# A change to a kernel

A Trainium2 kernel in Tile. Each change is traced through the code before it is run; then its result is given, and at the end why.

## The inputs

From the reference program:

~~~python
D_MODEL = 1024
BATCH = 1
SEQ = 2048
DEPTH = 1
N_ATTN_HEADS = 8
N_KV_HEADS = 2
HEAD_DIM = 64
ATTN_WIDTH = N_ATTN_HEADS * HEAD_DIM
N_IDX_HEADS = 4
IDX_DIM = 64
TOPK_MAX = 256
Q_BLOCK = 128
NUM_BUCKETS = 32
MAX_DISTANCE = 128
SSD_D_INNER = D_MODEL // 2
SSD_HEAD_DIM = 64
SSD_N_HEADS = SSD_D_INNER // SSD_HEAD_DIM
SSD_N_GROUPS = 2
SSD_D_STATE = 128
CONV_WIDTH = 4
CHUNK = 128
CONV_DIM = SSD_D_INNER + 2 * SSD_N_GROUPS * SSD_D_STATE
D_FF = 4 * D_MODEL
MIX_WIDTH = ATTN_WIDTH + SSD_D_INNER
EPS = 1e-6
IN_SPLIT_SIZES = (ATTN_WIDTH, N_KV_HEADS * HEAD_DIM, N_KV_HEADS * HEAD_DIM,
                  N_IDX_HEADS * IDX_DIM, IDX_DIM, N_IDX_HEADS,
                  SSD_D_INNER, CONV_DIM, SSD_N_HEADS)
IN_PROJ_DIM = (ATTN_WIDTH + 4 * N_KV_HEADS * HEAD_DIM // 2 + N_IDX_HEADS * IDX_DIM
               + IDX_DIM + N_IDX_HEADS + SSD_D_INNER + CONV_DIM + SSD_N_HEADS)
kernel_name = "hymba_dsa_ssd_hybrid_layer"
_drawn_inputs = setup_inputs
def setup_inputs(seed: int = 0) -> dict:
    key = jax.random.key(seed)
    ks = jax.random.split(key, 20)
    f32 = jnp.float32
    def gain(k, n):
        return 1.0 + 0.05 * jax.random.normal(k, (DEPTH, n), f32)
    dt0 = jnp.exp(jax.random.uniform(ks[9], (DEPTH, SSD_N_HEADS), f32)
                  * (math.log(0.1) - math.log(0.001)) + math.log(0.001))
    return {
        "x": jax.random.normal(ks[0], (BATCH, SEQ, D_MODEL), f32),
        "norm_pre_mix": gain(ks[1], D_MODEL),
        "norm_post_mix": gain(ks[2], D_MODEL),
        "norm_pre_mlp": gain(ks[3], D_MODEL),
        "norm_post_mlp": gain(ks[4], D_MODEL),
        "w_in": jax.random.normal(ks[5], (DEPTH, D_MODEL, IN_PROJ_DIM), f32) * D_MODEL ** -0.5,
        "k_idx_ln_w": gain(ks[6], IDX_DIM),
        "k_idx_ln_b": 0.02 * jax.random.normal(ks[7], (DEPTH, IDX_DIM), f32),
        "conv_w": jax.random.normal(ks[8], (DEPTH, CONV_WIDTH, CONV_DIM), f32) * CONV_WIDTH ** -0.5,
        "conv_b": 0.02 * jax.random.normal(ks[10], (DEPTH, CONV_DIM), f32),
        "dt_bias": dt0 + jnp.log(-jnp.expm1(-dt0)),
        "a_log": jnp.log(jax.random.uniform(ks[11], (DEPTH, SSD_N_HEADS), f32, 1.0, 16.0)),
        "d_skip": 1.0 + 0.1 * jax.random.normal(ks[12], (DEPTH, SSD_N_HEADS), f32),
        "ssd_norm_w": gain(ks[13], SSD_D_INNER),
        "w_out": jax.random.normal(ks[14], (DEPTH, MIX_WIDTH, D_MODEL), f32) * MIX_WIDTH ** -0.5,
        "w_mlp_up": jax.random.normal(ks[15], (DEPTH, D_MODEL, D_FF), f32) * D_MODEL ** -0.5,
        "w_mlp_down": jax.random.normal(ks[16], (DEPTH, D_FF, D_MODEL), f32) * D_FF ** -0.5,
        "rel_bias": 0.5 * jax.random.normal(ks[17], (NUM_BUCKETS, N_ATTN_HEADS), f32),
    }
def setup_inputs(seed=0):
    import zlib
    import numpy as np
    out = dict(_drawn_inputs(seed))
    spreads = {}
    factors = {'k_idx_ln_w': 3.561, 'k_idx_ln_b': 7.267, 'conv_b': 2.802}
    for name, (base, spread) in spreads.items():
        noise = np.random.default_rng([zlib.crc32(name.encode()), seed]).standard_normal(out[name].shape)
        drawn = base * np.exp(spread * noise) if base else spread * noise
        out[name] = __import__('jax').numpy.asarray(drawn.astype(out[name].dtype))
    for name, factor in factors.items():
        out[name] = (out[name] * factor).astype(out[name].dtype)
    return out
~~~

## The kernel

This version passes the check below. Parts that the changes do not touch are left out, as marked.

~~~python
import math
from contextlib import ExitStack
import concourse.bass as bass
import concourse.tile as tile
from concourse import mybir
from concourse._compat import with_exitstack
F32 = mybir.dt.float32
F32R = mybir.dt.float32r
BF16 = mybir.dt.bfloat16
I8 = mybir.dt.int8
I32 = mybir.dt.int32
U32 = mybir.dt.uint32
AF = mybir.ActivationFunctionType
OP = mybir.AluOpType
# ... lines 15 to 17 left out
P = 128
L = 2048
D = 1024
T = 512
NT = L // T
NB = T // P
KT = D // P
DFF = 4096
H = 8
DH = 64
HI = 4
TOPK = 256
# ... lines 30 to 32 left out
C_Q, C_K, C_V, C_QI, C_KI, C_WI, C_Z, C_XBC, C_DT = 0, 512, 640, 768, 1024, 1088, 1092, 1604, 2628
@with_exitstack
def hybrid_layer(ctx, tc, x, n_pre_mix, n_post_mix, n_pre_mlp, n_post_mlp, w_in, lnw, lnb, conv_w,
                 conv_b, dt_bias, a_log, d_skip, ssd_nw, w_out, w_up, w_down, rel_bias,
                 c_ident, c_flip, c_stack, c_tri, c_trineg, c_caus, c_bucket, out, dbg=None):
    nc = tc.nc
    V, S, G, PE, SP = nc.vector, nc.scalar, nc.gpsimd, nc.tensor, nc.sync
    cp = ctx.enter_context(tc.tile_pool(name="cp", bufs=1))
# ... lines 41 to 52 stand in the diff
        return t
    def tap(name, ap):
        if dbg is not None and name in dbg:
            SP.dma_start(dbg[name], ap)
    ident = const(c_ident, [P, P], "ident")
    stack = const(c_stack, [P, DH], "stack")
    tri = const(c_tri, [P, P], "tri")
    trineg = const(c_trineg, [P, P], "trineg")
    caus = const(c_caus, [P, P], "caus")
# ... lines 62 to 68 stand in the diff
    SP.dma_start(rows[8:16], n_pre_mlp.rearrange("(k p) -> k p", p=P))
    SP.dma_start(rows[16:48], conv_w.rearrange("t (m p) -> (t m) p", p=P))
    SP.dma_start(rows[48:56], conv_b.rearrange("(m p) -> m p", p=P))
# ... lines 72 to 74 left out
    pr = pt("tp")
    PE.transpose(pr[:, 0:72], rows, ident[0:72, 0:72])
    cols = cp.tile([P, 72], F32, name="cols")
# ... lines 78 to 80 left out
    dsk = cp.tile([P, 4], F32, name="dsk")
# ... lines 82 to 90 left out
    V.tensor_tensor(rb, rb, rb31, op=OP.subtract)
    bucket = tl("t2", [32, 384], name="bucket")
    SP.dma_start(bucket, c_bucket)
    pr = pt("tp")
    PE.matmul(pr[0:H, 0:384], rb, bucket, start=True, stop=True)
    line = tl("t2", [H, 384], name="line")
    V.tensor_copy(line, pr[0:H, 0:384])
    line_d = dr.tile([H, 384], F32, name="line_d")
    SP.dma_start(line_d, line)
    skew = tl("x8", [P, H, 256], name="skew")
    src = line_d[:, :]
# ... lines 102 to 113 stand in the diff
    wsc = cp.tile([P, L // P, HI], F32, name="wsc")
    tails = cp.tile([P, 8, 3], F32, name="tails")
    V.memset(tails, 0.0)
# ... lines 117 to 123 stand in the diff
        xx = tl("s1", [P, n], name="rs_x")
        V.tensor_scalar(xx, v, EPS, None, op0=OP.add)
        yi = tl("s1", [P, n], I32, name="rs_y")
        V.tensor_scalar(yi.bitcast(U32), xx.bitcast(U32), 1, None, op0=OP.logical_shift_right)
# ... lines 128 to 139 left out
        (V if how else G).tensor_tensor(dst_lo, src_f, dst_hi.bitcast(F32), op=OP.subtract)
    def load_w(aps, shape, how=None):
        r = tl("wr", shape, name="wr")
        for sl, ap in aps:
            SP.dma_start(r[sl], ap)
        hi = tl("wh", shape, F32R, name="wh")
        lo = tl("wl", shape, F32R, name="wl")
        full = tuple(slice(None) for _ in shape)
        split(hi[full], lo[full], r[full], how)
        return hi, lo
    def mm3(o, ah, al, bh, bl, first, last):
        PE.matmul(o, ah, bh, start=first, stop=False)
        PE.matmul(o, ah, bl, start=False, stop=False)
        PE.matmul(o, al, bh, start=False, stop=last)
    ALL = slice(None)
    def w_cols(w, spans):
        aps, at = [], 0
        for c0, n in spans:
# ... lines 158 to 169 left out
    def proj(w, spans, u, tag="mm"):
        hi, lo, m = w_cols(w, spans)
        p = pt(tag, "p_mm")
        for k in range(KT):
# ... lines 174 to 179 stand in the diff
        ss = tl("s1", [P, NB], name="ss")
        for j in range(2):
            SP.dma_start(xs[j], x[t0 + 2 * j * P:t0 + 2 * (j + 1) * P, :].rearrange("(b p) d -> p b d", p=P))
        blk = lambda b: xs[b // 2][:, b % 2, :]
# ... lines 184 to 186 left out
        V.tensor_scalar(ss, ss, 1.0 / D, None, op0=OP.mult)
        rsqrt(rs, ss, NB)
        for b in range(NB):
# ... lines 190 to 212 stand in the diff
        p = pt("tp", "p_tr")
        for b in range(NB):
            PE.transpose(p[:, b * P:b * P + 76], mi[:, b * P:(b + 1) * P], ident[0:76, 0:76])
# ... lines 216 to 220 left out
        V.tensor_reduce(mu, ki, axis=AX, op=OP.add)
        V.tensor_scalar(mu, mu, -1.0 / DH, None, op0=OP.mult)
        V.tensor_tensor(ki, ki, mu.unsqueeze(2).broadcast_to([P, NB, DH]), op=OP.add)
        sq = tl("t2", [P, NB, DH], name="sq")
        V.tensor_tensor(sq, ki, ki, op=OP.mult)
        var = tl("s1", [P, NB], name="var")
        V.tensor_reduce(var, sq, axis=AX, op=OP.add)
# ... lines 228 to 230 left out
        V.tensor_tensor(ki, ki, rv.unsqueeze(2).broadcast_to([P, NB, DH]), op=OP.mult)
# ... lines 232 to 236 left out
        hs = KI[0:DH, t0:t0 + T]
        S.activation(hs, kf, AF.Copy)
        V.tensor_tensor(KI[DH:P, t0:t0 + T], kf, hs.bitcast(F32), op=OP.subtract)
# ... lines 240 to 245 stand in the diff
            pg = tl("t4", [P, 2, T], F32R, name="qp")
            sc = 1.0 if m < 2 else 0.125
            S.activation(pg[:, 0, :], p, AF.Copy, scale=sc)
# ... lines 249 to 275 stand in the diff
        e = tl("s2", [P, NB, H], name="sp_e")
        V.scalar_tensor_tensor(e, xx, -1.0, xx, op0=OP.mult, op1=OP.max)
        S.activation(e, e, AF.Exp, scale=-1.0)
        r = tl("s2", [P, NB, H], name="sp_r")
        V.tensor_scalar(r, e, 2.0, None, op0=OP.add)
        V.reciprocal(r, r)
        V.tensor_tensor(e, e, r, op=OP.mult)
        s2 = tl("s2", [P, NB, H], name="sp_s")
        V.tensor_tensor(s2, e, e, op=OP.mult)
# ... lines 285 to 288 left out
        V.tensor_tensor(r, r, e, op=OP.mult)
        V.scalar_tensor_tensor(o, xx, 0.0, r, op0=OP.max, op1=OP.add)
    def ssd(t):
        cx, cbc, sz, dts = state[t]
        t0 = t * T
        adt = tl("s2", [P, NB, H], name="adt")
        V.tensor_tensor(adt, dts, nega.unsqueeze(1).broadcast_to([P, NB, H]), op=OP.mult)
        p = pt("tp", "p_cs")
        PE.matmul(p[:, 0:NB * H], tri, adt.rearrange("p b h -> p (b h)"), start=True, stop=True)
        cs = tl("s2", [P, NB, H], name="cs")
        V.tensor_copy(cs.rearrange("p b h -> p (b h)"), p[:, 0:NB * H])
        ncs = tl("s2", [P, NB, H], name="ncs")
# ... lines 301 to 307 stand in the diff
        for c in range(NB):
            i = t * NB + c
            sl = slice(c * P, (c + 1) * P)
            cb = tl("t4", [P, H, P], name="cb")
            SP.dma_start(cb, cs_d[c:c + 1].partition_broadcast(P))
            lm = tl("t4", [P, H, P], name="lm")
            V.tensor_tensor(lm, cb, trineg.unsqueeze(1).broadcast_to([P, H, P]), op=OP.add)
            dec = tl("s2", [P, H], name="dec")
            V.tensor_tensor(dec, cb[:, :, P - 1], ncs[:, c, :], op=OP.add)
            S.activation(dec, dec, AF.Exp)
            for h in range(H):
                S.activation(lm[:, h, :], lm[:, h, :], AF.Exp, bias=ncs[:, c, h:h + 1])
            S.activation(cb, cb, AF.Exp)
# ... lines 321 to 327 stand in the diff
            x3 = lambda a: a.rearrange("p (h d) -> p h d", d=DH)
            bc = lambda a: a.unsqueeze(2).broadcast_to([P, H, DH])
            V.tensor_tensor(x3(xd), x3(px), bc(dts[:, c, :]), op=OP.mult)
            xdd = tl("t2", [P, 512], name="xdd")
            G.tensor_tensor(x3(xdd), x3(xd), bc(dec), op=OP.mult)
            pb = pt("tp", "p_b")
            for g in range(2):
                PE.transpose(pb[:, g * P:(g + 1) * P], cbc[:, g, sl], ident)
            for g in range(2):
                PE.matmul(pb[:, 256 + g * P:256 + (g + 1) * P], cbc[:, g, sl], cbc[:, 2 + g, sl],
                          start=True, stop=True)
            bt = tl("t2", [P, 256], name="bt")
            S.activation(bt, pb[:, 0:256], AF.Copy)
            for g in range(2):
                hs = slice(4 * g, 4 * g + 4)
                V.tensor_tensor(lm[:, hs, :], lm[:, hs, :],
                                pb[:, 256 + g * P:256 + (g + 1) * P].unsqueeze(1).broadcast_to([P, 4, P]), op=OP.mult)
                G.tensor_tensor(cb[:, hs, :], cb[:, hs, :],
                                cbc[:, 2 + g, sl].unsqueeze(1).broadcast_to([P, 4, P]), op=OP.mult)
            yield
            py = pt("acc", "p_y")
            for h in range(H):
# ... lines 350 to 356 stand in the diff
            G.tensor_tensor(x3(st), x3(st), bc(dl), op=OP.mult)
            V.tensor_tensor(st, st, pst, op=OP.add)
            for m in range(4):
                V.scalar_tensor_tensor(cx[:, m, sl], cx[:, m, sl], dsk[:, m:m + 1], py[:, m * P:(m + 1) * P],
                                       op0=OP.mult, op1=OP.add)
            yield
        for m in range(4):
            G.tensor_tensor(cx[:, m, :], cx[:, m, :], sz[:, m, :], op=OP.mult)
        for g in range(2):
            p = pt("acc", "p_ms")
            for j in range(2):
                S.activation(sz[:, 2 * g + j, :], cx[:, 2 * g + j, :], AF.Square)
# ... lines 369 to 373 left out
            for j in range(2):
                m = 2 * g + j
                V.tensor_tensor(cx[:, m, :], cx[:, m, :], rt, op=OP.mult)
                pg = tl("t4", [P, 2, T], F32R, name="yp")
# ... lines 378 to 406 stand in the diff
                    r = tl("t2", [P, 512], name="relu")
                    S.activation(r[:, 0:w], p[:, 0:w], AF.Relu)
                    V.scalar_tensor_tensor(sc[:, j0:j0 + w], r[:, 0:w], wsc[:, i, h:h + 1], sc[:, j0:j0 + w],
                                           op0=OP.mult, op1=OP.add)
            yield
# ... lines 412 to 421 stand in the diff
            V.tensor_scalar(flag, cnt, float(2 * TOPK - n), float(1 << b), op0=OP.is_lt, op1=OP.mult)
            V.scalar_tensor_tensor(cnd, flag, (1 << (b - 1)) if b else 0, cnd, op0=OP.bitwise_xor, op1=OP.bitwise_xor)
            yield
        thr = tl("s1", [P, 1], name="thr")
        aux = tl("s1", [P, 1], name="aux")
        mag = tl("s1", [P, 1], I32, name="mag")
        V.tensor_scalar(mag, cnd, 0x7fffffff, None, op0=OP.bitwise_and)
# ... lines 429 to 443 stand in the diff
        V.scalar_tensor_tensor(eq, sc, 0.0, eq, op0=OP.is_lt, op1=OP.mult)
        V.tensor_tensor(mk, mk, eq, op=OP.add)
# ... lines 446 to 455 stand in the diff
            V.tensor_copy(mk[:, i * P:n], caus)
        else:
# ... lines 458 to 490 stand in the diff
                    V.tensor_scalar(nm, nm, -1.0, None, op0=OP.mult)
# ... lines 492 to 540 stand in the diff
            S.activation(junk_a[:, 0:D], blk(b), AF.Square, accum_out=ss[:, b:b + 1])
        V.tensor_scalar(ss, ss, 1.0 / D, None, op0=OP.mult)
        rs = tl("s1", [P, NB], name="rs")
        rsqrt(rs, ss, NB)
        wt = tl("t4", [P, D], name="wt")
        SP.dma_start(wt, w.rearrange("(o d) -> o d", o=1).partition_broadcast(P))
        for b in range(NB):
            xt = tl("t4", [P, D], name="xt")
# ... lines 549 to 559 stand in the diff
        uns = []
        for pair in range(2):
# ... lines 562 to 576 stand in the diff
                ss = tl("s1", [P, 2], name="ss2")
                for half in range(2):
                    S.activation(junk_a[:, 0:512], acc[2 * b + half], AF.Square, accum_out=ss[:, half:half + 1])
# ... lines 580 to 584 left out
                for half in range(2):
                    hs = slice(half * 512, (half + 1) * 512)
# ... lines 587 to 589 left out
                SP.dma_start(h_d[r0 + b * P:r0 + (b + 1) * P, :], h)
                S.activation(junk_a[:, 0:D], h, AF.Square, accum_out=ss[:, 1:2])
                V.tensor_scalar(ss[:, 1:2], ss[:, 1:2], 1.0 / D, None, op0=OP.mult)
# ... lines 593 to 598 stand in the diff
            for k in range(0, KT, 2):
                p = pt("tp", "p_tr")
                for j in range(2):
                    for b in range(2):
                        PE.transpose(p[:, (2 * j + b) * P:(2 * j + b + 1) * P], uns[pair][:, b, (k + j) * P:(k + j + 1) * P],
                                     ident)
                d = u2[k // 4][:, k % 4:k % 4 + 2]
# ... lines 606 to 674 stand in the diff
    import numpy as np
    eye = np.eye(P, dtype=np.float32)
# ... lines 677 to 698 left out
def kernel(**inputs):
# ... lines 700 to 703 left out
    args = [nc.dram_tensor(k, a.shape, mybir.dt.from_np(a.dtype), kind="ExternalInput").ap() for k, a in arrays.items()]
    args.append(nc.dram_tensor("out_0_dram", (L, D), F32, kind="ExternalOutput").ap())
# ... lines 706 to 709 left out
~~~

## The check

Each version is built for the chip and then run in the instruction-level simulator with its race detector on. The run must end, and the outputs must be finite and agree with the reference within bounds. A version can fail by a data race, a semaphore race, a deadlock, NaN or inf, wrong values, a read of memory that it has not written, or a refusal by the build. The simulator fills memory that was never written with NaN and refuses most reads of bytes that still belong to an earlier tile. Tile gives a tile its slot at its first write; tiles of one tag take their slots in the order in which the code first writes them, while other ready work may be reordered; a deadlock over slots is found when the kernel is built.

## Change 1, to the kernel above

~~~diff
--- before.py
+++ after.py
@@ -41,12 +41,13 @@
     sb = ctx.enter_context(tc.tile_pool(name="sb", bufs=2))
     ps = ctx.enter_context(tc.tile_pool(name="ps", bufs=2, space=PSUM))
     dr = ctx.enter_context(tc.tile_pool(name="dr", bufs=1, space=DRAM))
-    BUFS = dict(kT=2, wr=2, wh=2, wl=2, x8=5, sc=2, t4=4, t2=3, qs=2, mk=1)
+    BUFS = dict(kT=2, wr=2, wh=2, wl=2, x8=4, x8c=4, t4=3, t2=4, tq=2, qs=2, qi=1, mk=1)
+    BANKS = dict(mm=2, acc=2, ss=1, tp=2, po=1)
     def tl(tag, shape, dt=F32, name=None):
         tag = name if tag in ("s1", "s2") else tag
         return sb.tile(shape, dt, tag=tag, name=name or tag, bufs=BUFS.get(tag, 2))
     def pt(tag, name=None):
-        return ps.tile([P, 512], F32, tag=tag, name=name or tag, bufs=4 if tag == "acc" else 2)
+        return ps.tile([P, 512], F32, tag=tag, name=name or tag, bufs=BANKS[tag])
     def const(ap, shape, name, dt=F32):
         t = cp.tile(shape, dt, name=name)
         SP.dma_start(t, ap)
@@ -62,7 +63,8 @@
     ones = cp.tile([P, P], F32, name="ones")
     V.memset(ones, 1.0)
     junk_a = cp.tile([P, 2048], I8, name="junk_a")
-    junk_v = cp.tile([P, 2048], I8, name="junk_v")
+    tiny = cp.tile([P, 1], F32, name="tiny")
+    V.memset(tiny, 1.17549435e-38)
     rows = tl("t2", [72, P], name="rows")
     V.memset(rows, 0.0)
     SP.dma_start(rows[0:8], n_pre_mix.rearrange("(k p) -> k p", p=P))
@@ -102,12 +104,13 @@
     SP.dma_start(skew, bass.AP(src.tensor, src.offset, [[1, P], [384, H], [1, 256]]))
     flip = tl("t2", [P, P], name="flip")
     SP.dma_start(flip, c_flip)
-    toep = cp.tile([P, H, 256], F32, name="toep")
+    toep = tl("x8", [P, H, 256], name="toep")
+    toep_d = dr.tile([P, H, 256], F32, name="toep_d")
     for j in range(4):
         pr = pt("acc")
         PE.matmul(pr, flip, skew[:, 2 * j:2 * j + 2, :].rearrange("p h k -> p (h k)"), start=True, stop=True)
         V.tensor_copy(toep[:, 2 * j:2 * j + 2, :].rearrange("p h k -> p (h k)"), pr)
-    tap("toep", toep)
+    SP.dma_start(toep_d, toep)
     K1 = cp.tile([P, 2, L], F32R, name="K1")
     KI = cp.tile([P, L], F32R, name="KI")
     VV = cp.tile([P, L // P, 2, P], F32R, name="VV")
@@ -117,7 +120,7 @@
     st = cp.tile([P, 512], F32, name="st")
     V.memset(st, 0.0)
     q_d = dr.tile([2, 768, L], F32, name="q_d")
-    y_d = dr.tile([2, 512, L], F32, name="y_d")
+    mix_d = dr.tile([2, D, L], F32, name="mix_d")
     h_d = dr.tile([L, D], F32, name="h_d")
     m_d = dr.tile([L // P, P, L], BF16, name="m_d")
     def rsqrt(o, v, n):
@@ -174,6 +177,7 @@
             uh, ul = u[k // 4][:, k % 4, 0, :], u[k // 4][:, k % 4, 1, :]
             mm3(p[0:m], hi[:, k, :], lo[:, k, :], uh, ul, k == 0, k == KT - 1)
         return p
+    state = {}
     def in_proj(t):
         t0 = t * T
         xs = [tl("x8", [P, 2, D], name="x_in") for _ in range(2)]
@@ -190,23 +194,26 @@
             S.activation(blk(b), blk(b), AF.Copy, scale=rs[:, b:b + 1])
         u = [tl("kT", [P, 4, 2, T], F32R, name="u") for _ in range(2)]
         to_features(blk, w_pm, u)
-        p = proj(w_in, [(C_K, 128)], u)
-        for g in range(2):
-            hs = K1[0:DH, g, t0:t0 + T]
-            S.activation(hs, p[g * DH:(g + 1) * DH], AF.Copy)
-            V.tensor_tensor(K1[DH:P, g, t0:t0 + T], p[g * DH:(g + 1) * DH], hs.bitcast(F32), op=OP.subtract)
-        yield
-        p = proj(w_in, [(C_V, 128)], u)
-        vt = tl("t2", [P, T], name="vt")
-        S.activation(vt, p, AF.Copy)
-        p = pt("tp", "p_tr")
-        for b in range(NB):
-            PE.transpose(p[:, b * P:(b + 1) * P], vt[:, b * P:(b + 1) * P], ident)
-        pv = p.rearrange("p (b d) -> p b d", d=DH)
-        vv = VV[:, t * NB:(t + 1) * NB].rearrange("p b g d -> p (b g) d")
-        S.activation(vv[:, :, 0:DH], pv, AF.Copy)
-        V.tensor_tensor(vv[:, :, DH:P], pv, vv[:, :, 0:DH].bitcast(F32), op=OP.subtract)
-        yield
+        cx = tl("x8", [P, 4, T], name="cx")
+        cbc = tl("x8", [P, 4, T], name="cbc")
+        for m in range(8):
+            p = proj(w_in, [(C_XBC + m * P, 128)], u)
+            raw = tl("t4", [P, T + 4], name="raw")
+            V.tensor_copy(raw[:, 0:3], tails[:, m, :])
+            S.activation(raw[:, 3:T + 3], p, AF.Copy)
+            V.tensor_copy(tails[:, m, :], raw[:, T:T + 3])
+            acc = tl("t2", [P, T], name="cacc")
+            tap_w = lambda j: cols[:, 16 + j * 8 + m:17 + j * 8 + m]
+            V.tensor_scalar(acc, raw[:, 3:T + 3], tap_w(3), cols[:, 48 + m:49 + m], op0=OP.mult, op1=OP.add)
+            for j in range(3):
+                V.scalar_tensor_tensor(acc, raw[:, j:T + j], tap_w(j), acc, op0=OP.mult, op1=OP.add)
+            S.activation((cx if m < 4 else cbc)[:, m % 4, :], acc, AF.Silu)
+            yield
+        sz = tl("x8c", [P, 4, T], name="sz")
+        for m in range(4):
+            p = proj(w_in, [(C_Z + m * P, 128)], u)
+            S.activation(sz[:, m, :], p, AF.Silu)
+            yield
         p = proj(w_in, [(C_KI, 68), (C_DT, H)], u)
         mi = tl("t2", [76, T], name="mi")
         S.activation(mi, p[0:76], AF.Copy)
@@ -240,6 +247,24 @@
         dts = tl("dt", [P, NB, H], name="dts")
         softplus(dts, mt[:, :, 68:76])
         yield
+        state[t] = cx, cbc, sz, dts
+        p = proj(w_in, [(C_K, 128)], u)
+        for g in range(2):
+            hs = K1[0:DH, g, t0:t0 + T]
+            S.activation(hs, p[g * DH:(g + 1) * DH], AF.Copy)
+            V.tensor_tensor(K1[DH:P, g, t0:t0 + T], p[g * DH:(g + 1) * DH], hs.bitcast(F32), op=OP.subtract)
+        yield
+        p = proj(w_in, [(C_V, 128)], u)
+        vt = tl("t2", [P, T], name="vt")
+        S.activation(vt, p, AF.Copy)
+        p = pt("tp", "p_tr")
+        for b in range(NB):
+            PE.transpose(p[:, b * P:(b + 1) * P], vt[:, b * P:(b + 1) * P], ident)
+        pv = p.rearrange("p (b d) -> p b d", d=DH)
+        vv = VV[:, t * NB:(t + 1) * NB].rearrange("p b g d -> p (b g) d")
+        S.activation(vv[:, :, 0:DH], pv, AF.Copy)
+        V.tensor_tensor(vv[:, :, DH:P], pv, vv[:, :, 0:DH].bitcast(F32), op=OP.subtract)
+        yield
         for m in range(6):
             c0 = (C_QI + m * P) if m < 2 else (C_Q + (m - 2) * P)
             p = proj(w_in, [(c0, 128)], u)
@@ -249,27 +274,6 @@
             V.scalar_tensor_tensor(pg[:, 1, :], p, sc, pg[:, 0, :].bitcast(F32), op0=OP.mult, op1=OP.subtract)
             SP.dma_start(q_d[:, m * P:(m + 1) * P, t0:t0 + T].rearrange("s p t -> p s t"), pg.bitcast(F32))
             yield
-        cx = tl("x8", [P, 4, T], name="cx")
-        cbc = tl("x8", [P, 4, T], name="cbc")
-        for m in range(8):
-            p = proj(w_in, [(C_XBC + m * P, 128)], u)
-            raw = tl("t4", [P, T + 4], name="raw")
-            V.tensor_copy(raw[:, 0:3], tails[:, m, :])
-            S.activation(raw[:, 3:T + 3], p, AF.Copy)
-            V.tensor_copy(tails[:, m, :], raw[:, T:T + 3])
-            acc = tl("t2", [P, T], name="cacc")
-            tap_w = lambda j: cols[:, 16 + j * 8 + m:17 + j * 8 + m]
-            V.tensor_scalar(acc, raw[:, 3:T + 3], tap_w(3), cols[:, 48 + m:49 + m], op0=OP.mult, op1=OP.add)
-            for j in range(3):
-                V.scalar_tensor_tensor(acc, raw[:, j:T + j], tap_w(j), acc, op0=OP.mult, op1=OP.add)
-            S.activation((cx if m < 4 else cbc)[:, m % 4, :], acc, AF.Silu)
-            yield
-        sz = tl("x8", [P, 4, T], name="sz")
-        for m in range(4):
-            p = proj(w_in, [(C_Z + m * P, 128)], u)
-            S.activation(sz[:, m, :], p, AF.Silu)
-            yield
-        state[t] = cx, cbc, sz, dts
     def softplus(o, v):
         xx = tl("s2", [P, NB, H], name="sp_x", )
         V.tensor_tensor(xx, v, dtb.unsqueeze(1).broadcast_to([P, NB, H]), op=OP.add)
@@ -301,7 +305,7 @@
         V.tensor_scalar(ncs, cs, -1.0, None, op0=OP.mult)
         p = pt("tp", "p_cs")
         PE.transpose(p[0:NB * H, 0:P], cs.rearrange("p b h -> p (b h)"), ident)
-        cst = tl("s2", [NB * H, P], name="cst")
+        cst = tl("t2", [NB * H, P], name="cst")
         V.tensor_copy(cst, p[0:NB * H, 0:P])
         cs_d = dr.tile([NB, H, P], F32, name=f"cs_d{t}")
         SP.dma_start(cs_d.rearrange("b h l -> (b h) l"), cst)
@@ -321,7 +325,7 @@
             dl = tl("s2", [P, H], name="dl")
             V.tensor_copy(dl, cb[:, :, P - 1])
             yield
-            px = pt("tp", "p_x")
+            px = pt("ss", "p_x")
             for m in range(4):
                 PE.transpose(px[:, m * P:(m + 1) * P], cx[:, m, sl], ident)
             xd = tl("t2", [P, 512], name="xd")
@@ -350,7 +354,7 @@
                 o = py[(h % 2) * DH:(h % 2 + 1) * DH, (h // 2) * P:(h // 2 + 1) * P]
                 PE.matmul(o, xd[:, h * DH:(h + 1) * DH], lm[:, h, :], start=True, stop=False)
                 PE.matmul(o, st[:, h * DH:(h + 1) * DH], cb[:, h, :], start=False, stop=True)
-            pst = pt("acc", "p_st")
+            pst = pt("po", "p_st")
             for g in range(2):
                 PE.matmul(pst[:, g * 256:(g + 1) * 256], bt[:, g * P:(g + 1) * P], xdd[:, g * 256:(g + 1) * 256],
                           start=True, stop=True)
@@ -378,29 +382,27 @@
                 S.activation(pg[:, 0, :], cx[:, m, :], AF.Copy, scale=w_ssd[:, m:m + 1])
                 V.scalar_tensor_tensor(pg[:, 1, :], cx[:, m, :], w_ssd[:, m:m + 1], pg[:, 0, :].bitcast(F32),
                                        op0=OP.mult, op1=OP.subtract)
-                SP.dma_start(y_d[:, m * P:(m + 1) * P, t0:t0 + T].rearrange("s p t -> p s t"), pg.bitcast(F32))
-            yield
-    def q_stack(rows0, i, var):
-        for part in range(2):
-            yield part, q_d[part ^ var, rows0:rows0 + 4 * DH, i * P:(i + 1) * P].rearrange("(h d) t -> d h t", d=DH)
-    def load_stack(rows0, i):
-        qs = tl("qs", [P, 2, 4, P], F32R, name="qs")
+                SP.dma_start(mix_d[:, 512 + m * P:512 + (m + 1) * P, t0:t0 + T].rearrange("s p t -> p s t"), pg.bitcast(F32))
+            yield
+    def load_stack(r0, i, nh, tag):
+        qs = tl(tag, [P, 2, nh, P], F32R, name=tag)
         for var in range(2):
-            for part, ap in q_stack(rows0, i, var):
-                SP.dma_start(qs[part * DH:(part + 1) * DH, var].bitcast(F32), ap)
+            for part in range(2):
+                SP.dma_start(qs[part * DH:(part + 1) * DH, var].bitcast(F32),
+                             q_d[part ^ var, r0:r0 + nh * DH, i * P:(i + 1) * P].rearrange("(h d) t -> d h t", d=DH))
         return qs
     def topk(i):
         if i < 2:
             return
         n = (i + 1) * P
-        qs = load_stack(0, i)
-        sc = tl("sc", [P, n], name="sc")
+        qs = load_stack(0, i, HI, "qi")
+        sc = tl("x8c", [P, n], name="sc")
         for j0 in range(0, n, 512):
             w = min(512, n - j0)
             for h in range(HI):
-                p = pt("tp", "p_ix")
-                PE.matmul(p[:, 0:w], qs[:, 0, h, :], KI[:, j0:j0 + w], start=True, stop=False)
-                PE.matmul(p[:, 0:w], qs[:, 1, h, :], KI[:, j0:j0 + w], start=False, stop=True)
+                p = pt("tp" if h % 2 else "ss", "p_ix")
+                for var in range(2):
+                    PE.matmul(p[:, 0:w], qs[:, var, h, :], KI[:, j0:j0 + w], start=var == 0, stop=var == 1)
                 if h == 0:
                     V.tensor_scalar(sc[:, j0:j0 + w], p[:, 0:w], 0.0, wsc[:, i, 0:1], op0=OP.max, op1=OP.mult)
                 else:
@@ -412,10 +414,10 @@
         V.tensor_tensor(sc[:, i * P:n], sc[:, i * P:n], caus, op=OP.add)
         tap(f"sc{i}", sc)
         cnt = tl("s1", [P, 1], name="cnt")
-        V.tensor_scalar(junk_v[:, 0:n], sc, 0.0, None, op0=OP.is_ge, op1=OP.add, accum_out=cnt)
+        S.activation(junk_a[:, 0:n], sc, AF.Sign, bias=tiny, accum_out=cnt)
         flag = tl("s1", [P, 1], I32, name="flag")
         cnd = tl("s1", [P, 1], I32, name="cnd")
-        V.tensor_scalar(cnd, cnt, float(TOPK), -1.0, op0=OP.is_lt, op1=OP.mult)
+        V.tensor_scalar(cnd, cnt, float(2 * TOPK - n), -1.0, op0=OP.is_lt, op1=OP.mult)
         V.tensor_scalar(cnd, cnd, -1073741824, None, op0=OP.bitwise_xor)
         for b in range(30, -1, -1):
             S.activation(junk_a[:, 0:n], sc, AF.Sign, bias=cnd.bitcast(F32), accum_out=cnt)
@@ -429,15 +431,15 @@
         V.tensor_scalar(aux, mag.bitcast(F32), 1.17549435e-38, None, op0=OP.is_ge)
         V.tensor_tensor(mag.bitcast(F32), mag.bitcast(F32), aux, op=OP.mult)
         V.scalar_tensor_tensor(thr, cnd.bitcast(F32), -1.0, aux, op0=OP.mult, op1=OP.mult)
-        V.tensor_scalar(junk_v[:, 0:n], sc, thr, None, op0=OP.is_gt, op1=OP.add, accum_out=cnt)
+        mk = tl("t4", [P, n], BF16, name="mk_out")
+        V.tensor_scalar(mk, sc, thr, None, op0=OP.is_gt, op1=OP.add, accum_out=cnt)
         V.tensor_scalar(aux, mag.bitcast(F32), float(2.0 ** -24 * (1 + 2.0 ** -10)), None, op0=OP.mult)
         V.scalar_tensor_tensor(aux, cnt, float(TOPK), aux, op0=OP.is_ge, op1=OP.mult)
         V.tensor_tensor(thr, thr, aux, op=OP.add)
-        V.tensor_scalar(junk_v[:, 0:n], sc, thr, None, op0=OP.is_gt, op1=OP.add, accum_out=cnt)
+        V.tensor_scalar(mk, sc, thr, None, op0=OP.is_gt, op1=OP.add, accum_out=cnt)
         V.tensor_scalar(cnt, cnt, -float(TOPK), -BIG, op0=OP.add, op1=OP.mult)
         eq = tl("t4", [P, n], BF16, name="eq")
         V.tensor_scalar(eq, sc, thr, -BIG, op0=OP.is_equal, op1=OP.mult)
-        mk = tl("mk", [P, n], BF16, name="mk")
         V.tensor_scalar(mk, sc, thr, -BIG, op0=OP.is_lt, op1=OP.mult)
         yield
         V.tensor_tensor_scan(sc, eq, eq, cnt, op0=OP.add, op1=OP.bypass)
@@ -446,10 +448,9 @@
         SP.dma_start(m_d[i, :, 0:n], mk)
         tap(f"mk{i}", mk)
         yield
-    def attention(i, mixa):
-        n = (i + 1) * P
-        nb = i + 1
-        mk = tl("mk", [P, n], BF16, name="mk_in")
+    def attention(i):
+        n, nb = (i + 1) * P, i + 1
+        mk = tl("mk", [P, n], BF16, name="mk")
         if i < 2:
             if i:
                 V.memset(mk[:, 0:i * P], 0.0)
@@ -458,33 +459,35 @@
             SP.dma_start(mk, m_d[i, :, 0:n])
         lo_key = max(i - 1, 0) * P
         den = tl("s1", [P, H], name="den")
-        pa = None
-        outs = []
-        for g in range(2):
-            qs = load_stack(256 + g * 256, i)
-            pw = []
-            if g == 0:
-                pair = tl("kT", [P, 2, n], name="pp2")
-                pw = [pair[:, 0, :], pair[:, 1, :]]
-            for hh in range(4):
-                h = 4 * g + hh
-                if hh == len(pw):
-                    pw.append(tl("sc" if h == 7 else "x8", [P, n], name="pp"))
-                pp = pw[hh]
+        pws = {}
+        def logits(pr):
+            g = pr // 2
+            qs = load_stack(256 + pr * P, i, 2, "qs")
+            tq = tl("tq", [P, 2, 256], name="tq")
+            SP.dma_start(tq, toep_d[:, 2 * pr:2 * pr + 2, :])
+            if n <= 1024:
+                both = tl("x8c", [P, 2, n], name="pp")
+                pws[pr] = [both[:, 0, :], both[:, 1, :]]
+            else:
+                pws[pr] = [tl("x8c", [P, n], name="pp") for _ in range(2)]
+            for hh in range(2):
+                h, pp = 2 * pr + hh, pws[pr][hh]
                 mx = tl("s1", [P, 4], name="mx")
                 nch = 0
                 for j0 in range(0, n, 512):
                     w = min(512, n - j0)
-                    p = pt("acc" if nch % 2 else "mm", "p_s")
-                    PE.matmul(p[:, 0:w], qs[:, 0, hh, :], K1[:, g, j0:j0 + w], start=True, stop=False)
-                    PE.matmul(p[:, 0:w], qs[:, 1, hh, :], K1[:, g, j0:j0 + w], start=False, stop=True)
+                    p = pt("ss", "p_s")
+                    for var in range(2):
+                        PE.matmul(p[:, 0:w], qs[:, var, hh, :], K1[:, g, j0:j0 + w], start=var == 0, stop=var == 1)
                     a, b = max(lo_key, j0), j0 + w
                     if b > a:
                         o = a - (i - 1) * P
-                        V.tensor_tensor(p[:, a - j0:w], p[:, a - j0:w], toep[:, h, o:o + b - a], op=OP.add)
+                        V.tensor_tensor(p[:, a - j0:w], p[:, a - j0:w], tq[:, hh, o:o + b - a], op=OP.add)
                     V.tensor_tensor_reduce(out=pp[:, j0:j0 + w], in0=p[:, 0:w], in1=mk[:, j0:j0 + w], scale=1.0,
                                            scalar=-3e38, op0=OP.add, op1=OP.max, accum_out=mx[:, nch:nch + 1])
                     nch += 1
+                    if j0 + w < n:
+                        yield
                 nm = tl("s1", [P, 1], name="nm")
                 if nch > 1:
                     V.tensor_reduce(nm, mx[:, 0:nch], axis=AX, op=OP.max)
@@ -492,49 +495,59 @@
                 else:
                     V.tensor_scalar(nm, mx[:, 0:1], -1.0, None, op0=OP.mult)
                 S.activation(pp, pp, AF.Exp, bias=nm, accum_out=den[:, h:h + 1])
-            po = pt("acc", "p_o")
-            for kb in range(nb):
+                yield
+        yield from logits(0)
+        ots = []
+        po = None
+        nch = -(-n // 512)
+        for pr in range(4):
+            g, c0 = pr // 2, (pr % 2) * 256
+            ahead = logits(pr + 1) if pr < 3 else iter(())
+            if pr % 2 == 0:
+                po = pt("po", "p_o")
+                ot = tl("t2", [P, 512], name="ot")
+                ots.append(ot)
+            steps = range(0, nb, 2)
+            done = 0.0
+            for kb in steps:
+                ks = range(kb, min(kb + 2, nb))
+                w = len(ks) * 256
                 p = pt("tp", "p_pt")
-                for hh in range(4):
-                    PE.transpose(p[:, hh * P:(hh + 1) * P], pw[hh][:, kb * P:(kb + 1) * P], ident)
+                for j, kk in enumerate(ks):
+                    for hh in range(2):
+                        PE.transpose(p[:, j * 256 + hh * P:j * 256 + (hh + 1) * P], pws[pr][hh][:, kk * P:(kk + 1) * P], ident)
                 pg = tl("t4", [P, 2, 512], F32R, name="ppt")
-                S.activation(pg[:, 0, :], p, AF.Copy)
-                V.tensor_tensor(pg[:, 1, :], p, pg[:, 0, :].bitcast(F32), op=OP.subtract)
-                for j in range(2):
-                    PE.matmul(po, VV[:, kb, g, :], pg[:, j, :], start=kb == 0 and j == 0, stop=kb == nb - 1 and j == 1)
-            ot = tl("t2", [P, 512], name="ot")
-            S.activation(ot, po, AF.Copy)
-            outs.append(ot)
-        pa = pt("acc", "p_a")
-        for g in range(2):
-            for hh in range(4):
-                h = 4 * g + hh
-                PE.matmul(pa[:, h * DH:(h + 1) * DH], outs[g][:, hh * P:(hh + 1) * P], stack, start=True, stop=True)
+                S.activation(pg[:, 0, 0:w], p[:, 0:w], AF.Copy)
+                V.tensor_tensor(pg[:, 1, 0:w], p[:, 0:w], pg[:, 0, 0:w].bitcast(F32), op=OP.subtract)
+                for j, kk in enumerate(ks):
+                    for part in range(2):
+                        PE.matmul(po[:, c0:c0 + 256], VV[:, kk, g, :], pg[:, part, j * 256:(j + 1) * 256],
+                                  start=kk == 0 and part == 0, stop=kk == nb - 1 and part == 1)
+                done += 2 * nch / len(steps)
+                while done >= 1.0:
+                    done -= 1.0
+                    next(ahead, None)
+                yield
+            for _ in ahead:
+                pass
+            S.activation(ot[:, c0:c0 + 256], po[:, c0:c0 + 256], AF.Copy)
+        pa = pt("ss", "p_a")
+        for h in range(H):
+            PE.matmul(pa[:, h * DH:(h + 1) * DH], ots[h // 4][:, (h % 4) * P:(h % 4 + 1) * P], stack, start=True, stop=True)
         V.reciprocal(den, den)
         at = tl("t2", [P, 512], name="at")
         V.tensor_tensor(at.rearrange("p (h d) -> p h d", d=DH), pa.rearrange("p (h d) -> p h d", d=DH),
                         den.unsqueeze(2).broadcast_to([P, H, DH]), op=OP.mult)
-        tap(f"at{i}", at)
         p = pt("tp", "p_at")
         for m in range(4):
             PE.transpose(p[:, m * P:(m + 1) * P], at[:, m * P:(m + 1) * P], ident)
-        bs = slice((i % NB) * P, (i % NB + 1) * P)
-        p3 = p.rearrange("p (m t) -> p m t", t=P)
-        S.activation(mixa[:, :, 0, bs], p3, AF.Copy)
-        V.tensor_tensor(mixa[:, :, 1, bs], p3, mixa[:, :, 0, bs].bitcast(F32), op=OP.subtract)
-    def rows_product(w, r0, nk, lhs, evac):
-        for half in range(2):
-            acc = [pt("acc", "p_acc") for _ in range(NB)]
-            for kk in range(0, nk, 2):
-                ap = w[r0 + kk * P:r0 + (kk + 2) * P, half * 512:(half + 1) * 512].rearrange("(k p) c -> p k c", p=P)
-                hi, lo = load_w([((ALL, ALL, ALL), ap)], [P, 2, 512])
-                for k in (kk, kk + 1):
-                    lh, ll = lhs(k)
-                    for b in range(NB):
-                        bs = slice(b * P, (b + 1) * P)
-                        mm3(acc[b], lh[:, bs], ll[:, bs], hi[:, k - kk, :], lo[:, k - kk, :], k == 0, k == nk - 1)
-            for b in range(NB):
-                evac(b, half, acc[b])
+        pg = tl("t4", [P, 2, 512], F32R, name="atp")
+        S.activation(pg[:, 0, :], p, AF.Copy)
+        V.tensor_tensor(pg[:, 1, :], p, pg[:, 0, :].bitcast(F32), op=OP.subtract)
+        for part in range(2):
+            SP.dma_start(mix_d[part, 0:512, i * P:(i + 1) * P].rearrange("(m p) t -> p m t", p=P),
+                         pg[:, part, :].bitcast(F32).rearrange("p (m t) -> p m t", t=P))
+        yield
     def post_norm(blk, w, resid, t):
         ss = tl("s1", [P, NB], name="ss")
         for b in range(NB):
@@ -549,11 +562,12 @@
             SP.dma_start(xt, resid[t * T + b * P:t * T + (b + 1) * P, :])
             V.scalar_tensor_tensor(blk(b), blk(b), rs[:, b:b + 1], wt, op0=OP.mult, op1=OP.mult)
             V.tensor_tensor(blk(b), blk(b), xt, op=OP.add)
-    def out_proj(t, mixa):
-        mixs = tl("kT", [P, 4, 2, T], F32R, name="mixs")
-        for s in range(2):
-            SP.dma_start(mixs[:, :, s, :].bitcast(F32),
-                         y_d[s, :, t * T:(t + 1) * T].rearrange("(m p) t -> p m t", p=P))
+    def out_proj(t):
+        mix = [tl("kT", [P, 4, 2, T], F32R, name="mix") for _ in range(2)]
+        for j in range(2):
+            for s in range(2):
+                SP.dma_start(mix[1 - j][:, :, s, :].bitcast(F32),
+                             mix_d[s, (1 - j) * 512:(2 - j) * 512, t * T:(t + 1) * T].rearrange("(m p) t -> p m t", p=P))
         wts = tl("x8", [P, 2, D], name="wts")
         for j, w in enumerate((n_post_mix, n_pre_mlp)):
             SP.dma_start(wts[:, j, :], w.rearrange("(o d) -> o d", o=1).partition_broadcast(P))
@@ -562,15 +576,16 @@
             r0 = t * T + pair * 2 * P
             xh = tl("x8", [P, 2, D], name="xh")
             SP.dma_start(xh, x[r0:r0 + 2 * P, :].rearrange("(b p) d -> p b d", p=P))
-            acc = [pt("acc", "p_acc") for _ in range(4)]
-            for k in range(KT):
+            acc = [pt("acc" if j < 2 else "mm", "p_acc") for j in range(4)]
+            for k in (4, 5, 6, 7, 0, 1, 2, 3):
                 hi, lo = load_w([((ALL, ALL), w_out[k * P:(k + 1) * P, :])], [P, D], k % 2)
-                m = (mixa if k < 4 else mixs)[:, k % 4]
+                m = mix[k // 4][:, k % 4]
                 for b in range(2):
                     bs = slice((pair * 2 + b) * P, (pair * 2 + b + 1) * P)
                     for half in range(2):
                         hs = slice(half * 512, (half + 1) * 512)
-                        mm3(acc[2 * b + half], m[:, 0, bs], m[:, 1, bs], hi[:, hs], lo[:, hs], k == 0, k == KT - 1)
+                        mm3(acc[2 * b + half], m[:, 0, bs], m[:, 1, bs], hi[:, hs], lo[:, hs], k == 4, k == 3)
+                yield
             un = tl("x8", [P, 2, D], name="un")
             uns.append(un)
             for b in range(2):
@@ -593,6 +608,7 @@
                 rs = tl("s1", [P, 1], name="rs1")
                 rsqrt(rs, ss[:, 1:2], 1)
                 V.scalar_tensor_tensor(un[:, b, :], h, rs, wts[:, 1, :], op0=OP.mult, op1=OP.mult)
+                yield
         u2 = [tl("kT", [P, 4, 2, T], F32R, name="u2") for _ in range(2)]
         for pair in range(2):
             ps_ = slice(pair * 2 * P, (pair + 1) * 2 * P)
@@ -606,69 +622,76 @@
                 p3 = p.rearrange("p (k t) -> p k t", k=2)
                 S.activation(d[:, :, 0, ps_], p3, AF.Copy)
                 V.tensor_tensor(d[:, :, 1, ps_], p3, d[:, :, 0, ps_].bitcast(F32), op=OP.subtract)
-        return u2
-    def mlp(t, u2):
+                yield
+        state["u2"] = u2
+    def mlp(t):
+        u2 = state["u2"]
         ys = [tl("x8", [P, 2, D], name="y") for _ in range(2)]
         blk = lambda b: ys[b // 2][:, b % 2, :]
-        for c in range(DFF // 512):
-            gs = []
-            for mp in range(2):
-                gt = tl("x8", [P, 2, 2, T], F32R, name="g")
-                for mj in range(2):
-                    p = proj(w_up, [((c * 4 + mp * 2 + mj) * P, P)], u2)
-                    r = tl("t2", [P, T], name="r")
-                    S.activation(r, p, AF.Relu)
-                    V.tensor_tensor(r, r, r, op=OP.mult)
-                    S.activation(gt[:, mj, 0, :], r, AF.Copy)
-                    V.tensor_tensor(gt[:, mj, 1, :], r, gt[:, mj, 0, :].bitcast(F32), op=OP.subtract)
-                    yield
-                gs.append(gt)
-            def evac(b, half, p, c=c):
-                o = blk(b)[:, half * 512:(half + 1) * 512]
-                if c == 0:
-                    V.tensor_copy(o, p)
-                else:
-                    V.tensor_tensor(o, o, p, op=OP.add)
-            rows_product(w_down, c * 512, 4, lambda k: (gs[k // 2][:, k % 2, 0, :], gs[k // 2][:, k % 2, 1, :]), evac)
-            yield
-            yield
+        for c in range(DFF // 256):
+            gt = tl("x8", [P, 2, 2, T], F32R, name="g")
+            for mj in range(2):
+                p = proj(w_up, [((c * 2 + mj) * P, P)], u2)
+                r = tl("t2", [P, T], name="r")
+                S.activation(r, p, AF.Relu)
+                V.tensor_tensor(r, r, r, op=OP.mult)
+                S.activation(gt[:, mj, 0, :], r, AF.Copy)
+                V.tensor_tensor(gt[:, mj, 1, :], r, gt[:, mj, 0, :].bitcast(F32), op=OP.subtract)
+                yield
+            for half in range(2):
+                hs = slice(half * 512, (half + 1) * 512)
+                ap = w_down[c * 256:(c + 1) * 256, hs].rearrange("(k p) c -> p k c", p=P)
+                hi, lo = load_w([((ALL, ALL, ALL), ap)], [P, 2, 512])
+                for b in range(NB):
+                    bs = slice(b * P, (b + 1) * P)
+                    p = pt("acc", "p_dn")
+                    for k in range(2):
+                        mm3(p, gt[:, k, 0, bs], gt[:, k, 1, bs], hi[:, k, :], lo[:, k, :], k == 0, k == 1)
+                    o = blk(b)[:, hs]
+                    if c == 0:
+                        V.tensor_copy(o, p)
+                    else:
+                        V.tensor_tensor(o, o, p, op=OP.add)
+                yield
         post_norm(blk, n_post_mlp, h_d, t)
         for b in range(NB):
             SP.dma_start(out[t * T + b * P:t * T + (b + 1) * P, :], blk(b))
-    state = {}
-    def weave(main, n, *others):
-        done = [0.0] * len(others)
-        for _ in main:
-            for j, (g, m) in enumerate(others):
-                done[j] += m / n
-                while done[j] >= 1.0:
-                    done[j] -= 1.0
+    def weave(main, tasks):
+        left = [[g, n, a, b, 0] for g, n, a, b in tasks]
+        for at, _ in enumerate(main):
+            for e in left:
+                g, n, a, b, done = e
+                want = n * min(max((at + 1 - a) / (b - a), 0.0), 1.0)
+                while e[4] < want:
+                    e[4] += 1
                     next(g, None)
-        for g, m in others:
-            for _ in g:
+        for e in left:
+            for _ in e[0]:
                 pass
     def chain(*gens):
         for g in gens:
             yield from g
-    def ksteps(*blocks):
-        return sum(-(-(i + 1) // 4) + 33 for i in blocks if i >= 2)
-    def kpair(t):
-        a, b = (4 * t, 4 * t + 2), (4 * t + 1, 4 * t + 3)
-        return [(chain(*(topk(i) for i in q)), ksteps(*q)) for q in (a, b)]
-    def mix(t):
-        mixa = tl("kT", [P, 4, 2, T], F32R, name="mixa")
-        for i in range(t * NB, (t + 1) * NB):
-            attention(i, mixa)
-        return out_proj(t, mixa)
-    NF, NS, NM = 21, 14, 48
-    weave(in_proj(0), NF)
-    weave(in_proj(1), NF, (ssd(0), NS), *kpair(0))
-    weave(in_proj(2), NF, (ssd(1), NS))
-    weave(in_proj(3), NF, (ssd(2), NS))
-    weave(ssd(3), NS)
+    def defer(f, *a):
+        yield from f(*a)
+    def ktasks(t, a, b):
+        for q in ((4 * t, 4 * t + 2), (4 * t + 1, 4 * t + 3)):
+            yield chain(*(topk(i) for i in q)), sum(-(-(i + 1) // 4) + 33 for i in q if i >= 2), a, b
+    def ctask(t, a, b):
+        blocks = range(4 * t, 4 * t + 4)
+        n = sum(2 * -(-(i + 1) // 4) + 4 * -(-(i + 1) // 2) + 1 for i in blocks)
+        return chain(*(attention(i) for i in blocks)), n, a, b
+    stask = lambda t, a, b: (defer(ssd, t), 15, a, b)
+    weave(chain(*(in_proj(t) for t in range(NT))),
+          [stask(0, 14, 36), *ktasks(0, 21, 40), stask(1, 36, 57), ctask(0, 40, 63), stask(2, 57, 76), *ktasks(1, 63, 84),
+           stask(3, 77, 84)])
+    NW = 28 + 64
     for t in range(NT):
-        u2 = mix(t)
-        weave(mlp(t, u2), NM, *(kpair(t + 1) if t + 1 < NT else ()))
+        tasks = []
+        if t + 1 < NT:
+            tasks.append(ctask(t + 1, 0, 46))
+        if t + 2 < NT:
+            tasks += ktasks(t + 2, 46, NW)
+        weave(chain(out_proj(t), defer(mlp, t)), tasks)
 _INS = ["x", "norm_pre_mix", "norm_post_mix", "norm_pre_mlp", "norm_post_mlp", "w_in", "k_idx_ln_w", "k_idx_ln_b",
         "conv_w", "conv_b", "dt_bias", "a_log", "d_skip", "ssd_norm_w", "w_out", "w_mlp_up", "w_mlp_down", "rel_bias"]
 def _consts():
~~~

### Trace

**Step 1. Hunks in order.**
- `BUFS`: `x8` 5→4, new `x8c=4`, `t4` 4→3, `t2` 3→4, new `tq` and `qi`; `sc` goes. `BANKS` sets PSUM to mm 2, acc 2, ss 1, tp 2, po 1.
- `junk_v` goes and `tiny` comes. `toep` moves to tag `x8` and DRAM `toep_d`; `y_d` becomes `mix_d`.
- `in_proj` is reordered: XBC, Z, KI/DT, `state[t]`, K, V, then Q. `sz` moves to `x8c`.
- `ssd`: `cst` to `t2`, `px` to bank `ss`, `pst` to bank `po`, output to `mix_d` rows 512 and up.
- `topk`: `qi`, `sc` in `x8c`, Sign count with `tiny`, comparisons written to `mk` (`t4`).
- `attention` becomes a generator over head pairs, writing `mix_d` rows 0:512.
- `out_proj` reads `mix_d`, takes k in order 4..7, 0..3, and yields. `mlp` uses 256-wide blocks. `weave` is driven by windows.

**Step 2. PSUM space.** 2+2+1+2+1 = 8 banks of [P,512] fp32. That is the 8 banks of 2 KiB per partition, and it fits.

**Step 3. SBUF space.** Tagged tiles in KiB: kT 2×16=32, wr/wh/wl 24 (4 KiB shapes), x8 32, x8c 32, t4 12, t2 8, tq 4, qs 4, qi 8, mk 4. The sum is 160 KiB. The old tags give 32+24+40+16+16+6+8+4 = 146. The visible persistent tiles (K1 16, KI 8, VV 16, st 2, junk_a 2 and the constants) come to about 47.4 KiB; the old version has toep 8 and junk_v 2 on top. `cst` leaves s2, saving 1 KiB. Net growth is +14−10−1 = +3 KiB.
In bytes, 163840+48544 = 212384 before the small s1/s2/dt tiles. Those are roughly 3.4 KB, giving about 215.8 KB. The old version by the same sum is about 212.8 KB.
The Trainium skill's SBUF page gives 224 KiB active and about 208 KiB (212992 B) after the DMA scratch. By that figure the old version sits on the line and the new one is over. However, `rt` and the rest of `rsqrt` are left out, as is the construction of `nc`, so neither the total nor the scratch reserve can be fixed. This stays an open risk.

**Step 4. Is state ready in time?** `in_proj` yields 8+4+1+1+1+6 = 21 times. The yield after `dts` is at=12, 33, 54 and 75, and `state[t]` is set on the next resume. The ssd tasks first step at 14, 36, 57 and 77, so each comes after its state. ssd yields 4×3+2 = 14, and 15 steps exhaust it. `ktasks(0,21,40)` start after the q yield at=20, so `q_d`, KI and wsc are written.

**Step 5. Are masks and mixes written before they are read?** topk yields ceil((i+1)/4)+31+2, which matches `+ 33`; its last yield follows the `m_d` DMA. The tasks finish at at=39 and attention starts at 40. attention yields 2·nch + 4·ceil(nb/2) + 1, which matches `ctask`; its last yield follows the `mix_d` DMAs. `out_proj` has 16+4+8 = 28 yields and `mlp` 16·4 = 64, together `NW`. Every DRAM reader is coded after its writer.

**Step 6. x8 slots.** cx0, cbc0, cx1, cbc1 fill four. The xs of in_proj(2) come after at=41, and ssd(0) ended at at=35. The xs of in_proj(3) come after at=62, and ssd(1) ended at 56. In `out_proj`: wts, xh0, un0, xh1, then un1 takes xh0's slot. In `mlp`: two y and two g. Four suffice.

**Step 7. x8c slots.** at 29–35: sz0, sz1 and two sc. at 50–56: sz1, sz2 and two pp. at 71–75: sz2, sz3 and two sc. Beyond n=1024, attention holds two singles for each of two pairs, four in all, and topk starts only at 46, after `ctask` ends. Four suffice.

**Step 8. t4 with three slots.** At at=38 both topk chains can sit at the yield holding mk and eq, four tiles for three slots. Does that close a cycle? The rest of chain a (scan, two vector operations, the DMA) first-writes no t4 tile, so it can run while eq of chain b waits. No cycle.

**Step 9. Bank `po`, one slot, shared by p_o and p_st.** attention holds it over two pairs. A waiting `pst(c)` keeps `xdd` and `bt` in t2 and holds up `st`. A cycle needs later t2 or t4 tiles placed before the writes that release po.
- ssd(1) pst at at=43 falls after attention yield 5. Held: xdd, bt and ots0, leaving one t2 slot once py frees xd. cacc passes through it, then the second ot at yield 6; po is freed in yield 7, same at.
- at=47: freed in yield 12, same at.
- at=51: ots0 comes at yield 19 with room; freed at yield 21, at=52.
- ssd(2) runs after `ctask` in the list: pst at 59 waits behind p_o of yields 32–36. t2 holds xdd, bt, ots0, then ots1 at yield 34. No other t2 tile comes between. t4 holds cb and lm of the next chunk, leaving one slot for ppt and qp. Chunk 1's px and xd come after yield 36.

No cycle appears. Beside the tiles held through the wait, the margin is one slot.

**Step 10. Bank `ss`.** px is freed by xd, p_ix by its sc or relu read, p_s by the reduce, p_a by `at`. Where t2 is full in step 9, no px precedes the needed p_s.

**Step 11. kT.** mix takes two, then u2 takes two after mix's last read. attention no longer uses kT. It closes.

**Step 12. Accumulation in po.** Columns 0:256 finish before the `start` of columns 256:512. That start clears bits of the bank, not data, and the first half accumulates no further. Values stay right. The 256-column halves of `p_pt` match `j * 256`.

**Step 13. Values.** Sign count: pos−neg < 2·TOPK−n is the same as pos < TOPK; `tiny` makes 0 count as positive. Bias column `o` for i=0 starts at 128, inside 256. `k == 4` and `k == 3` bracket the new k order. `mix[1]` holds rows 512:1024, which are k 4..7. `mk` as a bf16 output holds 0 or 1, and its accumulator `cnt` is fp32.

**Step 14. Weighing.** No ordering, value or slot fault was found. The riskiest new access is `pst` in the single po bank; `S.activation(ot[:, c0:c0 + 256], po...)` releases it before any blocked t2 tile is needed. The main doubt is the SBUF total of step 3, which would be a build refusal. A missed slot cycle ranks second. The forecast leans to a pass.

Verdict before the run: it passes the check (chance of passing: 66 in 100).

### Result

The version deadlocked.

~~~text
DeadlockException: Deadlock detected!
Tile qi_9654 (needed by I-9655, InstDMACopy from kernel.py::391) is waiting for a slot of tag 'qi' (without tag= or offset=, a tile's tag is its name) of pool 'sb' (bufs=1); all of that tag's slots are held by qi_9604.
Tile mix_12101 (needed by I-12102, InstDMACopy from kernel.py::569) is waiting for a slot of tag 'kT' of pool 'sb' (bufs=2); all of that tag's slots are held by u2_8115, u2_8116.
Tile qs_12373 (needed by I-12374, InstDMACopy from kernel.py::391) is waiting for a slot of tag 'qs' (without tag= or offset=, a tile's tag is its name) of pool 'sb' (bufs=2); all of that tag's slots are held by qs_12136, qs_12233.
Tile tq_12378 (needed by I-12379, InstDMACopy from kernel.py::467) is waiting for a slot of tag 'tq' (without tag= or offset=, a tile's tag is its name) of pool 'sb' (bufs=2); all of that tag's slots are held by tq_12141, tq_12238.
Tile wh_9994 (needed by I-9996, InstTensorScalarPtr from kernel.py::140) is waiting for a slot of tag 'wh' (without tag= or offset=, a tile's tag is its name) of pool 'sb' (bufs=2); all of that tag's slots are held by wh_9899, wh_9943.
Tile wr_10082 (needed by I-10083, InstDMACopy from kernel.py::147) is waiting for a slot of tag 'wr' (without tag= or offset=, a tile's tag is its name) of pool 'sb' (bufs=2); all of that tag's slots are held by wr_10034, wr_9992.
If the tiles on a line above must be live at the same time, raise bufs= for their tag or give some of them another tag.
  line 729, in kernel: with tile.TileContext(nc) as tc:
~~~

## Trying a fix

`qi_9654` waits for the only `qi` slot, held by `qi_9604`. `ktasks(2, 46, NW)` gives each chain 72 steps over 46 places, so at place 46 `topk(8)` takes two steps, then `topk(9)` takes two. `topk(8)` has n=1152, three chunks; its third, the last reader of its stack, is coded after `topk(9)`'s first `p_ix` tiles. Those need `qi_9654`, yet banks `ss` and `tp` are first written in code order: a cycle. `qi=1` in the change set it off. The waits on `wh`, `wr`, `kT`, `qs` and `tq` are likely followers. Both stacks must be live. A second `qi` slot would cost 4 KiB; `topk` and `attention` windows never overlap, so two shared `qs` slots of 4 KiB equal today's 4+4 KiB.

~~~diff
--- before.py
+++ after.py
@@ -42,5 +42,5 @@
     ps = ctx.enter_context(tc.tile_pool(name="ps", bufs=2, space=PSUM))
     dr = ctx.enter_context(tc.tile_pool(name="dr", bufs=1, space=DRAM))
-    BUFS = dict(kT=2, wr=2, wh=2, wl=2, x8=4, x8c=4, t4=3, t2=4, tq=2, qs=2, qi=1, mk=1)
+    BUFS = dict(kT=2, wr=2, wh=2, wl=2, x8=4, x8c=4, t4=3, t2=4, tq=2, qs=2, mk=1)
     BANKS = dict(mm=2, acc=2, ss=1, tp=2, po=1)
     def tl(tag, shape, dt=F32, name=None):
@@ -396,5 +396,5 @@
             return
         n = (i + 1) * P
-        qs = load_stack(0, i, HI, "qi")
+        qs = load_stack(0, i, HI, "qs")
         sc = tl("x8c", [P, n], name="sc")
         for j0 in range(0, n, 512):
~~~

Each chain now has its own stack slot, and the next `topk` of a chain loads only after both earlier stacks have had their last chunk coded. Attention tiles reuse the slots at windows 40, 46 and 63, always after the other user ends. SBUF stays equal: 8 KiB for the shared tag. What may still surface is a slot cycle in the later attention blocks, the space total, or a value fault that the build never reached; none was found, so a pass is likelier. Chance of passing: 76 in 100.

The patched version passed the check.

The run confirms that two stack slots close the cycle; it was not made on a chip. The patch cures the fault for the check, but gives up separate rings: stack loads at a handover wait for the other user's last reads. "Attention tiles reuse the slots at windows 40, 46 and 63" is wrong: `topk` takes them at 46 and 63.

## Why change 1 failed

The deciding rule is the check's own: tiles of one tag are first written in code order. A slot may therefore not wait for a read that is coded behind, and needs, such a first write which itself needs the slot. Before the change `topk` loaded its stack into tag `qs` with `qs=2`, one slot for each of the two chains that `kpair` wove together.

On a chip. The build stops while the instructions are being ordered, so no program exists and nothing reaches a chip.

The trace in hindsight. No step traced the slot of tag `qi` through the woven chains. Step 1 wrote "new `tq` and `qi`" without the count, and step 3 counted 8 KiB for `qi`, as if there were two slots. With `qi=1`, [P,2,4,P] takes 4 KiB, so the tagged sum is 156 KiB, not 160, and the net change is −1 KiB, not +3. The space doubt rested on that error. The patched version keeps 156 KiB and was built.

Step 10 closed bank `ss` with "p_ix by its sc or relu read", assuming that the matmuls before it could run. Comparing the steps taken at at=46 with the three chunks of block 8 would have shown the open stack.

In the prologue, blocks 2 and 3 have one chunk each. Blocks 4 and 5 get ceil(70/21)=4 steps at once against two chunks, and the turn that starts block 6 or 7 also runs both of its chunks, so no prologue pair shows the fault.

Step 8 looked at the two chains together, but only for `t4`. Step 14's "No ordering, value or slot fault was found" therefore covered a tag that had not been traced, and the code it judged had a slot fault there. Its riskiest access, `pst` in bank `po`, is not in the message, and the patched version passed with it unchanged.

To carry over. When a change leaves a tag fewer slots than the woven generators that hold its tiles across yields, run the weave's step counts for every window and ask whether a holder's last read is coded after, and needs, a later tile of a shared tag whose earlier tile the waiting generator can write only once it has the slot.
